# A change to a kernel

A Trainium2 kernel in Tile. Each change is traced through the code before it is run; then its result is given, and at the end why.

## The inputs

From the reference program:

~~~python
D_MODEL = 1024
BATCH = 1
SEQ = 1024
DEPTH = 2
D_BRANCH = D_MODEL
S5_GROUP = 16
S5_GROUPS = D_BRANCH // S5_GROUP
S5_STATE = 64
S5_DT_MIN = 1e-3
S5_DT_MAX = 1e-1
POOL_WINDOWS = (2, 4, 8, 16)
POOL_GROUP = D_BRANCH // len(POOL_WINDOWS)
CONV_EXPAND = 2
D_CONV = CONV_EXPAND * D_MODEL
CONV_WIDTH = 3
N_EVEN = (DEPTH + 1) // 2
N_ODD = DEPTH // 2
RMS_EPS = 1e-6
kernel_name = "hybrid_s5_pool_shortconv_trunk"
~~~

The reference program's inputs, by name, type and shape:

~~~text
x: float32 [1, 1024, 1024]
norm_g: float32 [2, 1024]
final_g: float32 [1024]
ev_w_in: float32 [1, 1024, 4096]
ev_w_out: float32 [1, 2048, 1024]
s5_a_re: float32 [1, 64, 64]
s5_a_im: float32 [1, 64, 64]
s5_log_dt: float32 [1, 64]
s5_b_re: float32 [1, 64, 64, 16]
s5_b_im: float32 [1, 64, 64, 16]
s5_c_re: float32 [1, 64, 16, 64]
s5_c_im: float32 [1, 64, 16, 64]
s5_d: float32 [1, 1024]
s5_w_glu: float32 [1, 1024, 2048]
s5_b_glu: float32 [1, 2048]
pool_w: float32 [1, 4, 256, 256]
pool_scale: float32 [1, 1024]
sc_w_in: float32 [1, 1024, 8192]
sc_conv_w: float32 [1, 3, 2048]
sc_conv_b: float32 [1, 2048]
sc_w_out: float32 [1, 2048, 1024]
~~~

## The kernel

This version passes the check below.

~~~python
import math
from contextlib import ExitStack
import concourse.bass as bass
import concourse.tile as tile
from concourse import mybir
from concourse._compat import with_exitstack
F32 = mybir.dt.float32
F32R = mybir.dt.float32r
I32 = mybir.dt.int32
AF = mybir.ActivationFunctionType
ALU = mybir.AluOpType
P = 128
T = 1024
D = 1024
NK = D // P
NG = 64
NH = 16
NJ = 8
NC = 128
EPS = 1e-6
MAGIC = 12582912.0
HOOK = None
@with_exitstack
def trunk(ctx: ExitStack, tc: tile.TileContext, a: dict, out: bass.AP):
    nc = tc.nc
    ctx.enter_context(tc.manual_schedule())
    cp = ctx.enter_context(tc.tile_pool(name="cp", bufs=1))
    ap_ = ctx.enter_context(tc.tile_pool(name="actp", bufs=1))
    wp = ctx.enter_context(tc.tile_pool(name="wp", bufs=2))
    sp = ctx.enter_context(tc.tile_pool(name="sp", bufs=1))
    dp = ctx.enter_context(tc.tile_pool(name="dp", bufs=1, space=bass.MemoryType.DRAM))
    ps_acc = ctx.enter_context(tc.tile_pool(name="ps_acc", bufs=3, space=bass.MemoryType.PSUM))
    ps_aux = ctx.enter_context(tc.tile_pool(name="ps_aux", bufs=2, space=bass.MemoryType.PSUM))
    V, A, G, PE, S = nc.vector, nc.scalar, nc.gpsimd, nc.tensor, nc.sync
    LD = nc.scalar
    ctr = [0]
    def slot(tag, shape, dtype=F32):
        ctr[0] += 1
        return sp.tile(shape, dtype, tag=tag, name=f"{tag}_{ctr[0]}")
    def blk(t):
        return t.rearrange("p (j c) -> p j c", j=NJ)
    vec = cp.tile([P, 112], F32, name="vec")
    S.dma_start(vec, a["vec"])
    g1, g2, gf, psc, bval, bgate = (vec[:, i * 8 : i * 8 + 8] for i in range(6))
    cw = [vec[:, 48 + 16 * i : 64 + 16 * i] for i in range(3)]
    cb = vec[:, 96:112]
    def acc_tile():
        ctr[0] += 1
        return ps_acc.tile([P, T], F32, tag="acc", name=f"acc_{ctr[0]}")
    def aux_tile():
        ctr[0] += 1
        return ps_aux.tile([P, 512], F32, tag="aux", name=f"aux_{ctr[0]}")
    act = {}
    def act_slot(k, shape):
        ctr[0] += 1
        return ap_.tile(shape, F32R, tag=f"a{k}", name=f"a{k}_{ctr[0]}")
    def act_tiles(k, shape=(T,)):
        t = act_slot(k, [P, 2, *shape])
        act[k] = (t[:, 0], t[:, 1])
        return act[k]
    def split_to(h, l, src, scale=None, e=None):
        if scale is None:
            A.activation(h, src, AF.Copy)
            (e or V).tensor_tensor(out=l, in0=src, in1=h, op=ALU.subtract)
        else:
            A.activation(h, src, AF.Copy, scale=scale)
            V.scalar_tensor_tensor(out=l, in0=src, scalar=scale, in1=h, op0=ALU.mult, op1=ALU.subtract)
    units = []
    class Unit:
        def __init__(self, src, mm, evac=None, cols=T, fetch=None):
            self.src, self.mm, self.evac, self.cols, self.fetch = src, mm, evac, cols, fetch
    def load(u):
        ctr[0] += 1
        u.raw = wp.tile([P, T], F32, tag="raw", name=f"raw_{ctr[0]}")
        LD.dma_start(u.raw[:, : u.cols], u.src)
    def wsplit(u):
        ctr[0] += 1
        u.hi = wp.tile([P, T], F32R, tag="whi", name=f"whi_{ctr[0]}")
        u.lo = wp.tile([P, T], F32R, tag="wlo", name=f"wlo_{ctr[0]}")
        c = u.cols
        split_to(u.hi[:, :c], u.lo[:, :c], u.raw[:, :c])
    def mm_k(u, acc, k, first, last, parts, wk=None):
        h, l = parts
        wk = k if wk is None else wk
        w1 = u.hi[:, wk * P : wk * P + P]
        w2 = u.lo[:, wk * P : wk * P + P]
        for i, (w, x) in enumerate(((w1, h), (w1, l), (w2, h))):
            for n in range(2):
                PE.matmul(acc[:, n * 512 : n * 512 + 512], lhsT=w, rhs=x[:, n * 512 : n * 512 + 512],
                          start=first and i == 0, stop=last and i == 2)
    def spread(work, n):
        done = 0
        for i in range(n):
            upto = (i + 1) * len(work) // n
            yield work[done:upto]
            done = upto
    def mm_full(u, work):
        u.acc = acc_tile()
        places = spread(work, NK - 1)
        for k in range(NK):
            if k:
                for f in next(places):
                    f()
            mm_k(u, u.acc, k, k == 0, k == NK - 1, act[k])
    pre, mids, post = {}, {}, {}
    def at(d, s, f):
        d.setdefault(s, []).append(f)
    def rms_work(sums_of, dst, n):
        nb = n // P
        def small():
            sums = sums_of()
            ps = aux_tile()
            for j in range(nb):
                for i, q in enumerate(sums):
                    PE.matmul(ps[:, j : j + 1], lhsT=q[:, j * P : j * P + P], rhs=ones[:, 0:1],
                              start=i == 0, stop=i == len(sums) - 1)
            av, y, t = (rsm[:, i, :nb] for i in range(3))
            ts(V, av, ps[:, :nb], 1.0 / D, ALU.mult, EPS, ALU.add)
            A.activation(y, av, AF.Sqrt)
            V.reciprocal(y, y)
            tt(V, t, av, y, ALU.mult)
            tt(V, t, t, y, ALU.mult)
            ts(V, t, t, -0.5, ALU.mult, 1.5, ALU.add)
            tt(V, y, y, t, ALU.mult)
            dg = dst().rearrange("p (a b) -> p a b", b=P)
            tt(V, dg, ident.unsqueeze(1).to_broadcast([P, nb, P]), y.unsqueeze(2).to_broadcast([P, nb, P]), ALU.mult)
        def rows():
            dg = dst()
            for i in range(0, n, 512):
                w = min(512, n - i)
                ps = aux_tile()
                PE.matmul(ps[:, :w], lhsT=ones, rhs=dg[:, i : i + w], start=True, stop=True)
                A.activation(dg[:, i : i + w], ps[:, :w], AF.Copy)
        return [small, rows]
    rs = {}
    ud = [dp.tile([P, NJ, NC], F32, name=f"ud{k}") for k in range(NK)]
    yd = [dp.tile([P, NJ, NC], F32, name=f"yd{k}") for k in range(NK)]
    sgad = [dp.tile([P, T], F32, name=f"sgad{k}") for k in range(NK)]
    ybd = [dp.tile([P, T], F32, name=f"ybd{k}") for k in range(NK)]
    hpd = [dp.tile([P, T], F32, name=f"hpd{k}") for k in range(NK)]
    y2d = dp.tile([16, P, T], F32, name="y2d")
    hrd = [dp.tile([P, T], F32, name=f"hrd{k}") for k in range(NK)]
    kd = dp.tile([NG, NH, 15, NH], F32, name="kd")
    con = cp.tile([P, 80], F32, name="con")
    ident = cp.tile([P, P], F32, name="ident")
    ones = cp.tile([P, P], F32, name="ones")
    G.memset(ones, 1.0)
    mask = con[:, 0:16]
    invc = con[:, 16:80]
    sgn = cp.tile([P, 1], F32, name="sgn")
    half_pi = cp.tile([P, 1], F32, name="half_pi")
    G.memset(half_pi, math.pi / 2)
    G.memset(sgn[0:64], 1.0)
    G.memset(sgn[64:128], -1.0)
    rsm = cp.tile([P, 3, 8], F32, name="rsm")
    psch = cp.tile([P, 8], F32, name="psch")
    bgh = cp.tile([P, 8], F32, name="bgh")
    LR = slot("LR", [P, 2, NG, 8])
    lreW = cp.tile([P, 2, 32], F32, name="lreW")
    limW = cp.tile([P, 2, 32], F32, name="limW")
    st1 = cp.tile([P, 2, 32], F32, name="st1")
    st2 = cp.tile([P, 2, 32], F32, name="st2")
    fri = cp.tile([P, 2, NG], F32, name="fri")
    s5 = {}
    def s5_loads_small():
        s5["tmp"] = slot("td0", [P, 32, NG])
        S.dma_start(s5["tmp"][:, 0:4], a["s5s"])
    def s5_loads():
        S.dma_start(ident, a["ident"])
        S.dma_start(con, a["con"])
        s5["P1"] = slot("t3", [P, NG, NH])
        s5["P2"] = slot("t4", [P, NG, NH])
        s5["C1"] = slot("C1", [P, NG, NH])
        S.dma_start(s5["P1"], a["bcat"])
        S.dma_start(s5["P2"], a["bswap"])
        S.dma_start(s5["C1"], a["ccat"])
    def tt(e, o, x, y, op):
        e.tensor_tensor(out=o, in0=x, in1=y, op=op)
    def ts(e, o, x, s1, op0, s2=None, op1=None):
        if s2 is None:
            e.tensor_scalar(out=o, in0=x, scalar1=s1, scalar2=None, op0=op0)
        else:
            e.tensor_scalar(out=o, in0=x, scalar1=s1, scalar2=s2, op0=op0, op1=op1)
    LN2HI = 0.693359375
    LN2LO = -2.12194440e-4
    EXPC = [1.0 / math.factorial(n) for n in range(2, 8)]
    def exp_ops(e, o, x, w):
        xc, k, r, q = w
        ki = q.bitcast(I32)
        ts(e, xc, x, -104.0, ALU.max, 89.0, ALU.min)
        ts(e, k, xc, 1.0 / math.log(2.0), ALU.mult, MAGIC, ALU.add)
        ts(e, k, k, -MAGIC, ALU.add)
        ts(e, r, k, -LN2HI, ALU.mult)
        tt(e, xc, xc, r, ALU.add)
        ts(e, r, k, -LN2LO, ALU.mult)
        tt(e, r, xc, r, ALU.add)
        ts(e, q, r, EXPC[5], ALU.mult, EXPC[4], ALU.add)
        for c in (EXPC[3], EXPC[2], EXPC[1], EXPC[0], 1.0, 1.0):
            tt(e, q, q, r, ALU.mult)
            ts(e, q, q, c, ALU.add)
        e.tensor_copy(o, q)
        ts(e, xc, k, 0.5, ALU.mult, MAGIC, ALU.add)
        ts(e, xc, xc, -MAGIC, ALU.add)
        tt(e, k, k, xc, ALU.subtract)
        for s in (xc, k):
            ts(e, r, s, 127.0, ALU.add, 8388608.0, ALU.mult)
            e.tensor_copy(ki, r)
            tt(e, o, o, q, ALU.mult)
    TWO_PI = 2.0 * math.pi
    C1PI = 6.28125
    C2PI = round((TWO_PI - C1PI) * 2.0**20) / 2.0**20
    C3PI = TWO_PI - C1PI - C2PI
    def cmul(e, ore, oim, ar, ai, br, bi, t):
        tt(e, t, ai, bi, ALU.mult)
        tt(e, ore, ar, br, ALU.mult)
        tt(e, ore, ore, t, ALU.subtract)
        tt(e, t, ai, br, ALU.mult)
        tt(e, oim, ar, bi, ALU.mult)
        tt(e, oim, oim, t, ALU.add)
    def s5_tables():
        e = G
        w = s5["tmp"]
        aR, aI, ldt = w[:, 0], w[:, 1], w[:, 2]
        dt, mag, ang, n, r, ab, sn, cs, lm1, den, rden, t, u = (w[:, i] for i in range(4, 17))
        work = [w[:, i] for i in range(17, 21)]
        tt(e, den, aR, aR, ALU.mult)
        tt(e, t, aI, aI, ALU.mult)
        tt(e, den, den, t, ALU.add)
        V.reciprocal(rden, den)
        exp_ops(e, dt, ldt, work)
        tt(e, ang, aI, dt, ALU.mult)
        ts(e, n, ang, 1.0 / TWO_PI, ALU.mult, MAGIC, ALU.add)
        ts(e, n, n, -MAGIC, ALU.add)
        tt_src = ang
        for c in (C1PI, C2PI, C3PI):
            ts(e, t, n, -c, ALU.mult)
            tt(e, r, tt_src, t, ALU.add)
            tt_src = r
        ts(e, r, r, -3.1415925, ALU.max, 3.1415925, ALU.min)
        A.activation(sn, r, AF.Sin)
        A.activation(ab, r, AF.Abs)
        A.activation(cs, ab, AF.Sin, bias=half_pi, scale=-1.0)
        tt(e, u, aR, dt, ALU.mult)
        exp_ops(e, mag, u, work)
        L = lambda ri, r0, r1: LR[:, ri, :, r0:r1]
        tt(e, LR[:, 0, :, 7], mag, cs, ALU.mult)
        tt(e, LR[:, 1, :, 7], mag, sn, ALU.mult)
        ts(e, lm1, LR[:, 0, :, 7], -1.0, ALU.add)
        tt(e, t, LR[:, 1, :, 7], aI, ALU.mult)
        tt(e, u, lm1, aR, ALU.mult)
        tt(e, u, u, t, ALU.add)
        tt(e, fri[:, 0], u, rden, ALU.mult)
        tt(e, t, lm1, aI, ALU.mult)
        tt(e, u, LR[:, 1, :, 7], aR, ALU.mult)
        tt(e, u, u, t, ALU.subtract)
        tt(e, fri[:, 1], u, rden, ALU.mult)
        tm = w[:, 21:29].rearrange("p a b -> p (a b)")
        tv = lambda m: tm[:, : 64 * m].rearrange("p (g m) -> p g m", m=m)
        bc = lambda x, m: x.to_broadcast([P, NG, m])
        cmul(e, L(0, 6, 7), L(1, 6, 7), L(0, 7, 8), L(1, 7, 8), L(0, 7, 8), L(1, 7, 8), tv(1))
        cmul(e, L(0, 4, 6), L(1, 4, 6), L(0, 6, 8), L(1, 6, 8), bc(L(0, 6, 7), 2), bc(L(1, 6, 7), 2), tv(2))
        cmul(e, L(0, 0, 4), L(1, 0, 4), L(0, 4, 8), L(1, 4, 8), bc(L(0, 4, 5), 4), bc(L(1, 4, 5), 4), tv(4))
        for i in range(2):
            p0 = slice(64 * i, 64 * i + 64)
            g0 = slice(32 * i, 32 * i + 32)
            for pl in range(2):
                e.tensor_copy(lreW[p0, pl], LR[p0, 0, g0, 0])
            ts(e, limW[p0, 0], LR[p0, 1, g0, 0], -1.0, ALU.mult)
            e.tensor_copy(limW[p0, 1], LR[p0, 1, g0, 0])
        s5["K"] = slot("K", [P, NG, NH])
        tt(e, s5["K"], mask.unsqueeze(1).to_broadcast([P, NG, NH]),
           w[:, 3].unsqueeze(2).to_broadcast([P, NG, NH]), ALU.mult)
        ts(e, s5["C1"], s5["C1"], sgn[:, 0:1], ALU.mult)
    def s5_b():
        P1, P2 = s5["P1"], s5["P2"]
        fr = fri[:, 0].unsqueeze(2).to_broadcast([P, NG, NH])
        fi = fri[:, 1].unsqueeze(2).to_broadcast([P, NG, NH])
        B1 = s5["B1"] = slot("B1", [P, NG, NH])
        B2 = s5["B2"] = slot("B2", [P, NG, NH])
        t = slot("t6", [P, NG, NH])
        ts(V, P2, P2, sgn[:, 0:1], ALU.mult, -1.0, ALU.mult)
        tt(V, t, P2, fi, ALU.mult)
        tt(V, B1, P1, fr, ALU.mult)
        tt(V, B1, B1, t, ALU.add)
        t = slot("t6", [P, NG, NH])
        tt(V, t, P1, fi, ALU.mult)
        tt(V, B2, P2, fr, ALU.mult)
        tt(V, B2, B2, t, ALU.subtract)
    IW = P + NH
    def z_ic():
        s5["IC"] = [slot(f"td{i}", [P, 8, IW]) for i in range(2)]
        for t in s5["IC"]:
            A.activation(t[:, :, 0:P], ident.unsqueeze(1).to_broadcast([P, 8, P]), AF.Copy)
    def z_build(k):
        gs = slice(8 * k, 8 * k + 8)
        Z = slot(f"t{2 + k % 2}", [P, 8, NH, NJ])
        t = slot(f"t{4 + k % 2}", [P, 8, NH, 7])
        sh = [P, 8, NH, 7]
        z = Z[:, :, :, 0:7]
        tt(G, t, s5["B2"][:, gs].unsqueeze(3).to_broadcast(sh), LR[:, 1, gs, 1:8].unsqueeze(2).to_broadcast(sh), ALU.mult)
        tt(V, z, s5["B1"][:, gs].unsqueeze(3).to_broadcast(sh), LR[:, 0, gs, 1:8].unsqueeze(2).to_broadcast(sh), ALU.mult)
        A.activation(Z[:, :, :, 7], s5["B1"][:, gs], AF.Copy)
        tt(G, z, z, t, ALU.add)
        A.activation(s5["IC"][k % 2][:, :, P:], s5["C1"][:, gs], AF.Copy)
        s5["Z", k] = Z.rearrange("p g h j -> p g (h j)")
    def t_work(k):
        def piece(g0, g1):
            if g0 == 0:
                s5["M", k] = slot(("t1", "t6")[k % 2], [P, 8, P])
            n = g1 - g0
            ps = aux_tile()
            v = ps[:, : IW * n].rearrange("p (g x) -> p g x", x=IW)
            for g in range(g0, g1):
                PE.matmul(v[:, g - g0], lhsT=s5["Z", k][:, g], rhs=s5["IC"][k % 2][:, g], start=True, stop=True)
            A.activation(s5["M", k][:, g0:g1], v[:, :, 0:P], AF.Copy)
            kk = s5["K"][:, 8 * k + g0 : 8 * k + g1]
            tt(V, kk, kk, v[:, :, P:], ALU.add)
        return [lambda: piece(0, 3), lambda: piece(3, 6), lambda: piece(6, 8)]
    def u_load(k, tag):
        t = slot(tag, [P, 8, NC])
        LD.dma_start(t, ud[k].rearrange("(g h) j c -> (h j) g c", g=8))
        s5["U"][k] = t
    def x_work(k):
        def piece(q):
            W, U = s5["W"], s5["U"][k]
            ps = aux_tile()
            for i in range(4):
                g = 4 * q + i
                PE.matmul(ps[:, i * P : i * P + P], lhsT=s5["M", k][:, g], rhs=U[:, g], start=True, stop=True)
            p0 = slice(64 * (k // 4), 64 * (k // 4) + 64)
            g0 = (k % 4) * 8 + 4 * q
            for ri in range(2):
                o = W[p0, ri, g0 : g0 + 4].rearrange("p a b -> p (a b)")
                if ri:
                    V.tensor_copy(o, ps[64:128])
                else:
                    A.activation(o, ps[0:64], AF.Copy)
        return [lambda: piece(0), lambda: piece(1)]
    def s5_kd():
        z = slot("t9", [P, 8, 112])
        V.memset(z, 0.0)
        S.dma_start(kd.rearrange("g h s x -> (g h) (s x)")[:, 128:240].rearrange("(p e) x -> p e x", e=8), z)
        for j in range(NJ):
            S.dma_start(kd[:, :, j, :].rearrange("g h x -> h g x"), s5["K"][j::NJ])
    def s5_scan():
        W = s5["W"]
        for c in range(1, NC):
            tt(G, st1, W[:, :, :, c - 1], lreW, ALU.mult)
            tt(G, st2, W[:, ::-1, :, c - 1], limW, ALU.mult)
            tt(G, W[:, :, :, c], W[:, :, :, c], st1, ALU.add)
            tt(G, W[:, :, :, c], W[:, :, :, c], st2, ALU.add)
    def y_prep(k):
        gs = slice(8 * k, 8 * k + 8)
        sh = [P, 8, 8, NH]
        Mo = slot(f"t{4 + k % 2}", sh)
        t = slot("t6", sh)
        for ri, dst in ((1, t), (0, Mo)):
            tt(G, dst, s5["C2" if ri else "C1"][:, gs].unsqueeze(2).to_broadcast(sh),
               LR[:, ri, gs, :].unsqueeze(3).to_broadcast(sh), ALU.mult)
        tt(G, Mo, Mo, t, ALU.add)
        s5["Mo", k] = Mo.rearrange("p g i x -> p g (i x)")
        Sq = slot(f"t{2 + k % 2}", [P, 8, NC])
        p0 = slice(64 * (k // 4), 64 * (k // 4) + 64)
        g0 = (k % 4) * 8
        for ri in range(2):
            A.activation(Sq[64 * ri : 64 * ri + 64], s5["W"][p0, ri, g0 : g0 + 8], AF.Copy)
        s5["Sq", k] = Sq
        u_load(k, f"t{8 - k % 2}")
    def mi_load(pk):
        Mi = slot(f"td{pk % 2}", [P, 16, P])
        for j in range(NJ):
            v = kd[16 * pk : 16 * pk + 16, :, j : j + 8, :]
            LD.dma_start(Mi[j::NJ], v.rearrange("g h s x -> h g (s x)"))
        s5["Mi", pk] = Mi
    def y_work(k):
        def piece(q):
            U, Mo, Sq, Mi = s5["U"][k], s5["Mo", k], s5["Sq", k], s5["Mi", k // 2]
            if q == 0:
                s5["Y", k] = slot(f"B{1 + k % 2}", [P, 8, NC])
                s5["gt"] = slot("K", [P, 2, 512])
            Y, w = s5["Y", k], s5["gt"][:, q]
            ps = aux_tile()
            for i in range(4):
                g = 4 * q + i
                PE.matmul(ps[:, i * P : i * P + P], lhsT=Mi[:, 8 * (k % 2) + g], rhs=U[:, g], start=True, stop=False)
                PE.matmul(ps[:, i * P + 1 : i * P + P], lhsT=Mo[:, g], rhs=Sq[:, g, 0 : NC - 1], start=False, stop=True)
            A.activation(w, ps, AF.Square)
            ts(V, w, w, 0.044715, ALU.mult, 1.0, ALU.add)
            tt(V, w, w, ps, ALU.mult)
            A.activation(w, w, AF.Tanh, scale=math.sqrt(2.0 / math.pi))
            V.scalar_tensor_tensor(out=Y[:, 4 * q : 4 * q + 4].rearrange("p a b -> p (a b)"), in0=w, scalar=1.0,
                                   in1=ps, op0=ALU.add, op1=ALU.mult)
        return [lambda: piece(0), lambda: piece(1)]
    def y_store(k):
        dst = yd[k].rearrange("(g h) j c -> h j g c", g=8)
        for i in range(NJ):
            S.dma_start(dst[:, NJ - 1 - i], s5["Y", k][NH * i : NH * i + NH])
    def evac_ua(m):
        def f(u):
            t = slot("t0", [P, T])
            tt(V, t, u.acc, rs["t"], ALU.mult)
            S.dma_start(ud[m].rearrange("p j c -> p (j c)"), t)
        return f
    def silu2(g, acc, th=None):
        th = acc if th is None else th
        tt(V, g, acc, rs["t"], ALU.mult)
        A.activation(th, g, AF.Tanh, scale=0.5)
        V.scalar_tensor_tensor(out=g, in0=th, scalar=1.0, in1=g, op0=ALU.add, op1=ALU.mult)
    def evac_ga(m):
        def f(u):
            g = slot("t0", [P, T])
            silu2(g, u.acc)
            S.dma_start(sgad[m], g)
        return f
    def shift_add(o, x, s):
        tt(V, o[:, s * P :], x[:, s * P :], x[:, : T - s * P], ALU.add) if s < 8 else None
        ob, xb = blk(o), blk(x)
        tt(V, ob[:, 0:s, 1:], xb[:, 0:s, 1:], xb[:, 8 - s : 8, 0 : P - 1], ALU.add)
        V.tensor_copy(ob[:, 0:s, 0:1], xb[:, 0:s, 0:1])
    pl = {}
    def evac_ub(m):
        gi, kk = m // 2, m % 2
        def f(u):
            w = 2 << gi
            x = slot(f"t{kk}", [P, T])
            tt(V, x, u.acc, rs["t"], ALU.mult)
            cur = x
            for lv in range(gi + 1):
                o = slot(f"t{2 + lv % 2}", [P, T])
                shift_add(o, cur, 1 << lv)
                cur = o
            p = slot("t4", [P, T])
            V.scalar_tensor_tensor(out=p, in0=cur, scalar=1.0 / w, in1=x, op0=ALU.mult, op1=ALU.subtract)
            iv = invc[:, 16 * gi : 16 * gi + 16].rearrange("p (j c) -> p j c", c=2)
            pb, xb, cbk = blk(p), blk(x), blk(cur)
            tt(V, pb[:, :, 0:2], cbk[:, :, 0:2], iv, ALU.mult)
            tt(V, pb[:, :, 0:2], pb[:, :, 0:2], xb[:, :, 0:2], ALU.subtract)
            if kk == 0:
                pl["h"] = slot("td0", [P, 2, T], F32R)
                pl["l"] = slot("td1", [P, 2, T], F32R)
            split_to(pl["h"][:, kk], pl["l"][:, kk], p)
        return f
    def evac_gb(m):
        def f(u):
            g = slot(f"t{5 + m % 2}", [P, T])
            silu2(g, u.acc, slot("t7", [P, T]))
            pl["g", m % 2] = g
        return f
    def mm_pool(u, work):
        u.accs = []
        for d in range(2):
            acc = acc_tile()
            for k in range(2):
                mm_k(u, acc, k, k == 0, k == 1, (pl["h"][:, k], pl["l"][:, k]), wk=2 * d + k)
            u.accs.append(acc)
    def evac_pool(gi):
        def f(u):
            for d in range(2):
                m = 2 * gi + d
                y = slot("t8" if d == 0 else "t4", [P, T])
                V.scalar_tensor_tensor(out=y, in0=u.accs[d], scalar=psch[:, m : m + 1], in1=pl["g", d],
                                       op0=ALU.mult, op1=ALU.mult)
                S.dma_start(ybd[m], y)
        return f
    D_ = {}
    def fetch(name, m, tags, src):
        def f():
            t = D_[name, m] = slot(tags[m % len(tags)], [P, T])
            LD.dma_start(t, src(m))
        return f
    def evac_fb(m):
        def f(u):
            x = D_["x", m]
            tt(V, x, u.acc, x, ALU.add)
            S.dma_start(hpd[m], x)
        return f
    HB = ("LR", "B1", "B2", "C1", "C2", "K", "t7", "t8")
    H0, H1 = slice(0, 512), slice(512, T)
    PARTS = {1: ("A11", "B11"), 6: ("S2", "T2"), 7: ("S3", "T3"), 5: ("S1", "T1"),
             2: ("A12", "B21"), 4: ("A22", "T4"), 3: ("S4", "B22")}
    ORDER = (1, 6, 7, 5, 2, 4, 3)
    op_ = {}
    def op_tiles(name):
        if name in ("B11", "T2"):
            if name == "B11":
                op_["big"] = slot("big", [P, 4, 4, 512], F32R)
            i = 0 if name == "B11" else 2
            op_[name] = (op_["big"][:, i], op_["big"][:, i + 1])
        elif name == "B21":
            op_[name] = tuple(slot(f"td{i}", [P, 4, 512], F32R) for i in range(2))
        else:
            i = 2 * ("T3", "T1", "T4", "B22").index(name)
            op_[name] = (act_slot(i, [P, 4, 512]), act_slot(i + 1, [P, 4, 512]))
    def op_split(name, k, src, scale=None, e=None):
        if k == 0:
            op_tiles(name)
        h, l = op_[name]
        split_to(h[:, k], l[:, k], src, scale, e)
    wring, bring = [0], [0, None]
    class Pair:
        def __init__(self, i, src, name, out, late, fetch=None):
            self.i, self.src, self.name, self.out, self.late, self.fetch = i, src, name, out, late, fetch
            self.bank, self.w, self.done = {}, {}, set()
        def load(self):
            self.raw = []
            for j in range(2):
                ctr[0] += 1
                t = slot(f"t{j}", [P, T]) if self.i % 2 else wp.tile([P, T], F32, tag="raw", name=f"raw_{ctr[0]}")
                LD.dma_start(t, self.src[j])
                self.raw.append(t)
            r0, r1 = self.raw
            self.a = {"A11": r0[:, H0], "A12": r0[:, H1], "A21": r1[:, H0], "A22": r1[:, H1]}
        def sums(self, i):
            if i not in (6, 7, 3):
                return
            a = self.a
            if i == 6:
                st = slot(f"t{2 + self.i % 2}", [P, 2, 512])
                a["S1"], a["S2"] = st[:, 0], st[:, 1]
                tt(G, a["S1"], a["A21"], a["A22"], ALU.add)
                tt(G, a["S2"], a["S1"], a["A11"], ALU.subtract)
            elif i == 7:
                a["S3"] = a["A11"]
                tt(G, a["S3"], a["A11"], a["A21"], ALU.subtract)
            else:
                a["S4"] = a["S2"]
                tt(G, a["S4"], a["A12"], a["S2"], ALU.subtract)
        def split(self, i):
            ctr[0] += 1
            t = wp.tile([P, 2, 512], F32R, tag=("whi", "wlo")[wring[0] % 2], name=f"ws_{ctr[0]}")
            wring[0] += 1
            self.w[i] = t
            split_to(t[:, 0], t[:, 1], self.a[PARTS[i][0]])
        def mm(self, i):
            if bring[0] % 2 == 0:
                bring[1] = acc_tile()
            bank = self.bank[i] = bring[1][:, (H0, H1)[bring[0] % 2]]
            bring[0] += 1
            h, l = op_[PARTS[i][1]]
            w = self.w[i]
            for k in range(4):
                w1, w2 = w[:, 0, k * P : k * P + P], w[:, 1, k * P : k * P + P]
                for j, (wt, x) in enumerate(((w1, h), (w1, l), (w2, h))):
                    PE.matmul(bank, lhsT=wt, rhs=x[:, k], start=k == 0 and j == 0, stop=k == 3 and j == 2)
        def post(self, i):
            bk = self.bank[i]
            if i == 1:
                self.o = [self.out(0), None]
                A.activation(self.o[0][:, H0], bk, AF.Copy)
            elif i == 6:
                tt(V, self.o[0][:, H1], self.o[0][:, H0], bk, ALU.add)
                if 2 in self.done:
                    self.first()
            elif i == 2:
                if 6 in self.done:
                    self.first()
            elif i == 7:
                self.o[1] = self.out(1)
                tt(V, self.o[1][:, H0], self.o[0][:, H1], bk, ALU.add)
            elif i == 5:
                tt(V, self.o[1][:, H1], self.o[1][:, H0], bk, ALU.add)
                tt(V, self.o[0][:, H1], self.o[0][:, H1], bk, ALU.add)
            elif i == 4:
                tt(V, self.o[1][:, H0], self.o[1][:, H0], bk, ALU.add)
                if self.fetch:
                    self.fetch()
            else:
                tt(V, self.o[0][:, H1], self.o[0][:, H1], bk, ALU.add)
            self.done.add(i)
            return self.late(self.o) if i == 3 else []
        def first(self):
            tt(V, self.o[0][:, H0], self.o[0][:, H0], self.bank[2], ALU.add)
    START = [(0, 1), (1, 1), (0, 2), (1, 2), (0, 6), (1, 6), (0, 7), (1, 7), (0, 5), (1, 5), (0, 4), (0, 3), (1, 4), (1, 3)]
    def run_pairs(pairs, work, pework, tail):
        seq = [(pairs[p], i) for p, i in START] + [(p, i) for p in pairs[2:] for i in ORDER]
        n = len(seq)
        later = []
        loads = {seq.index((p, 3)) - 1: pairs[p.i + 2] for p in pairs[:-2]}
        for t, (p, i) in enumerate(seq):
            for f in work.get(t, []):
                f()
            if t + 2 < n:
                seq[t + 2][0].split(seq[t + 2][1])
            if t + 4 < n:
                seq[t + 4][0].sums(seq[t + 4][1])
            if t:
                q, j = seq[t - 1]
                later += q.post(j)
            for f in tail.get(t - n + 7, []):
                f()
            for f in later[:2]:
                f()
            later = later[2:]
            if t in loads:
                loads[t].load()
            for f in pework.get(t, []):
                f()
            if HOOK: HOOK(f"{p.name}.{i}", t, nc)
            p.mm(i)
        def finish():
            q, j = seq[-1]
            for f in later + q.post(j):
                f()
        return finish
    def begin_pairs(pairs):
        for p, i in START[:2]:
            pairs[p].split(i)
    def glu_pair(m):
        def out(j):
            t = slot(HB[m] if j else ("t9", "t6")[m % 2], [P, T])
            if j:
                D_["ya", m] = t
            return t
        def fetch():
            D_["sga", m] = slot(f"t{4 + m % 2}", [P, T])
            LD.dma_start(D_["sga", m], sgad[m])
        def late(o):
            s, y = D_["sga", m], o[1]
            return [
                lambda: A.activation(o[0], o[0], AF.Tanh, bias=bgh[:, m : m + 1], scale=0.5),
                lambda: V.scalar_tensor_tensor(out=s, in0=o[0], scalar=1.0, in1=s, op0=ALU.add, op1=ALU.mult),
                lambda: V.scalar_tensor_tensor(out=y, in0=y, scalar=bval[:, m : m + 1], in1=s,
                                               op0=ALU.add, op1=ALU.mult),
            ]
        return Pair(m, (glu[8 + m], glu[m]), ("glu", m), out, late, fetch)
    ss2 = {}
    def evac_fa(m):
        def f(u):
            x = D_["hp", m]
            h = D_["h", m] = slot(HB[m], [P, T])
            tt(V, h, u.acc, x, ALU.add)
            S.dma_start(hrd[m], h)
            if m == 0:
                ss2["a"] = slot("t6", [P, T])
                A.activation(ss2["a"], h, AF.Square)
            else:
                q = slot(f"t{4 + m % 2}", [P, T])
                A.activation(q, h, AF.Square)
                tt(G, ss2["a"], ss2["a"], q, ALU.add)
        return f
    def fa_half(m, hs):
        u, x = units[idx["fa", m]], D_["hp", m]
        if hs is H0:
            D_["h", m] = slot(HB[m], [P, T])
            if m == 6:
                ss2["q"] = slot("t9", [P, 2, 512])
        h, q = D_["h", m], ss2["q"][:, m % 2]
        tt(V, h[:, hs], u.acc[:, hs], x[:, hs], ALU.add)
        A.activation(q, h[:, hs], AF.Square)
        tt(V, ss2["a"][:, hs], ss2["a"][:, hs], q, ALU.add)
        if hs is H1:
            S.dma_start(hrd[m], h)
    def mm_halves(hs):
        def f(u, work):
            places = spread(work, 15)
            us = [units[idx["fa", m]] for m in (6, 7)]
            for i, u in enumerate(us):
                if hs is H0:
                    u.acc = acc_tile()
                for k in range(NK):
                    if i or k:
                        for g in next(places):
                            g()
                    h, l = act[k]
                    w1, w2 = u.hi[:, k * P : k * P + P], u.lo[:, k * P : k * P + P]
                    for j, (w, x) in enumerate(((w1, h), (w1, l), (w2, h))):
                        PE.matmul(u.acc[:, hs], lhsT=w, rhs=x[:, hs], start=k == 0 and j == 0, stop=k == NK - 1 and j == 2)
        return f
    H_ = {}
    def x_pair(i):
        def late(v):
            H_["t"] = [None, None]
            c = H_["c"]
            def start(j):
                t = H_["t"][j] = slot(HB[2 + j], [P, T])
                n = 2 * i + j
                A.activation(t, v[j], AF.Identity, bias=cb[:, n : n + 1], scale=cw[2][:, n : n + 1])
            def tap(j, s):
                n = 2 * i + j
                t, w = H_["t"][j], cw[2 - s][:, n : n + 1]
                tb, vb = blk(t), blk(v[j])
                V.scalar_tensor_tensor(out=t[:, s * P :], in0=v[j][:, : T - s * P], scalar=w, in1=t[:, s * P :],
                                       op0=ALU.mult, op1=ALU.add)
                V.scalar_tensor_tensor(out=tb[:, 0:s, 1:], in0=vb[:, 8 - s :, 0 : P - 1], scalar=w, in1=tb[:, 0:s, 1:],
                                       op0=ALU.mult, op1=ALU.add)
            return [lambda: tt(G, v[1], v[1], c[1], ALU.mult), lambda: tt(V, v[0], v[0], c[0], ALU.mult),
                    lambda: start(0), lambda: tap(0, 1), lambda: tap(0, 2),
                    lambda: start(1), lambda: tap(1, 1), lambda: tap(1, 2)]
        return late
    def g_pair(i):
        def late(g):
            def one(j):
                th = slot(f"t{4 + j}", [P, T])
                A.activation(th, g[j], AF.Tanh, scale=0.5)
                V.scalar_tensor_tensor(out=g[j], in0=th, scalar=1.0, in1=g[j], op0=ALU.add, op1=ALU.mult)
                tt(G, H_["t"][j], H_["t"][j], g[j], ALU.mult)
            return [lambda: one(0), lambda: None, lambda: one(1)]
        return late
    def b_pair(i):
        def late(b):
            def one(j):
                tt(V, b[j], b[j], H_["t"][j], ALU.mult)
                S.dma_start(y2d[2 * i + j], b[j])
            return [lambda: one(0), lambda: one(1)]
        return late
    SC = (("c", 32, lambda i: lambda o: [], ("t9", HB[0])), ("x", 0, x_pair, ("t6", HB[1])),
          ("g", 48, g_pair, (HB[4], HB[5])), ("b", 16, b_pair, (HB[6], HB[7])))
    def sc_pair(i, j):
        key, base, kind, tags = SC[j]
        def out(r):
            if r == 0:
                H_[key] = [None, None]
            t = H_[key][r] = slot(tags[r], [P, T])
            return t
        return Pair(4 * i + j, (scin[base + 2 * i], scin[base + 2 * i + 1]), (key, i), out, kind(i))
    J_ = {}
    POOL_M = (1, 3, 5)
    def y2_load(half, n0, n1):
        if n0 == 0:
            J_["raw"] = slot("big", [P, 16, 512])
        LD.dma_start(J_["raw"][:, n0:n1], y2d[n0:n1, :, 512 * half : 512 * half + 512].rearrange("n p t -> p n t"))
    def y2_split(half, n, src=None):
        if n % 2 == 0:
            act_tiles(n // 2, (2, 512))
        h, l = act[n // 2]
        split_to(h[:, n % 2], l[:, n % 2], J_["raw"][:, n] if src is None else src, 0.5)
    def mm_j(m, kk, half):
        def f(u, work):
            if kk == 0:
                J_["acc"] = acc_tile()
            acc = u.acc = J_["acc"]
            places = spread(work, 3)
            for k in range(8):
                if k in (2, 4, 6):
                    for g in next(places):
                        g()
                n = kk * 8 + k
                h, l = act[n // 2]
                w1, w2 = u.hi[:, k * P : k * P + P], u.lo[:, k * P : k * P + P]
                for i, (w, x) in enumerate(((w1, h), (w1, l), (w2, h))):
                    PE.matmul(acc[:, 0:512], lhsT=w, rhs=x[:, n % 2], start=n == 0 and i == 0, stop=n == 15 and i == 2)
        return f
    def fetch_j(m, half):
        def f():
            t = J_["h", m] = slot(f"t{m % 2}", [P, 512])
            LD.dma_start(t, hrd[m][:, 512 * half : 512 * half + 512])
        return f
    def evac_j(m, half):
        def f(u):
            if m == 0 and half == 0:
                J_["td"] = slot("td0", [P, 4, 512])
            if m % 2 == 0:
                if half and m == 6:
                    J_["o", half, 3] = J_["td"][:, 0:2]
                else:
                    J_["o", half, m // 2] = slot(f"t{2 + 4 * half + m // 2}", [P, 2, 512])
            o = J_["o", half, m // 2][:, m % 2]
            tt(V, o, u.acc[:, 0:512], J_["h", m], ALU.add)
            q = J_["td"][:, 3 if m == 0 else 2]
            A.activation(q, o, AF.Square)
            if half and m in POOL_M:
                A.activation(o, o, AF.Copy, scale=gf[:, m : m + 1])
            if 0 < m < 7:
                tt(V, J_["td"][:, 3], J_["td"][:, 3], q, ALU.add)
        return f
    def j_rms():
        def sums():
            J_["rs"] = slot("rs", [P, 512])
            return [J_["td"][:, 3], J_["td"][:, 2]]
        return rms_work(sums, lambda: J_["rs"], 512)
    def j_norm(half, m, e=None):
        o = J_["o", half, m // 2][:, m % 2]
        if e is None:
            V.scalar_tensor_tensor(out=o, in0=o, scalar=gf[:, m : m + 1], in1=J_["rs"], op0=ALU.mult, op1=ALU.mult)
        else:
            tt(e, o, o, J_["rs"], ALU.mult)
        S.dma_start(out[m, :, 512 * half : 512 * half + 512], o)
    win, wout, glu, scin, scout, pw = a["win"], a["wout"], a["glu"], a["scin"], a["scout"], a["pw"]
    U_ = units.append
    idx = {}
    units_names = []
    def add(name, u):
        units_names.append(name)
        idx[name] = len(units)
        units.append(u)
    for m in range(8):
        add(("ua", m), Unit(win[m], mm_full, evac_ua(m)))
    ga = lambda m: add(("ga", m), Unit(win[8 + m], mm_full, evac_ga(m)))
    for m in range(2):
        ga(m)
    for gi in range(4):
        for m in (2 * gi, 2 * gi + 1):
            add(("ub", m), Unit(win[16 + m], mm_full, evac_ub(m)))
        for m in (2 * gi, 2 * gi + 1):
            add(("gb", m), Unit(win[24 + m], mm_full, evac_gb(m)))
        add(("pool", gi), Unit(pw[gi], mm_pool, evac_pool(gi), cols=512))
    for m in range(2, 8):
        ga(m)
    for m in range(8):
        add(("fb", m), Unit(wout[8 + m], mm_full, evac_fb(m),
                            fetch=fetch("x", m, ("t9", "rs"), lambda m: a["xT"][m])))
    glu_pairs = [glu_pair(m) for m in range(8)]
    for m in range(8):
        half = {6: H0, 7: H1}.get(m)
        add(("fa", m), Unit(wout[m], mm_halves(half) if half else mm_full, None if half else evac_fa(m),
                            fetch=fetch("hp", m, ("t2", "t3"), lambda m: hpd[m]) if m < 7 else None))
    sc_pairs = [sc_pair(i, j) for i in range(8) for j in range(4)]
    for half in range(2):
        for m in range(8):
            add(("j", half, m, 0), Unit(scout[m], mm_j(m, 0, half)))
            add(("j", half, m, 1), Unit(scout[8 + m], mm_j(m, 1, half), evac_j(m, half), fetch=fetch_j(m, half)))
    s5["U"] = {}
    def w_alloc():
        s5["W"] = slot("big", [P, 2, 32, NC])
    def at_mid(s, work):
        mids.setdefault(s, []).extend(work)
    at(pre, 4, s5_b)
    UT = ("t7", "t8", "t9")
    at(pre, 5, lambda: (z_ic(), z_build(0), z_build(1), u_load(0, UT[0])))
    at(pre, 6, w_alloc)
    for k in range(8):
        s = 6 + k // 2
        t, x = t_work(k), x_work(k - 1) if k else [lambda: None] * 2
        b = [lambda k=k: z_build(k + 2)] if k < 6 else []
        n = [lambda k=k: u_load(k + 1, UT[(k + 1) % 3])] if k < 7 else []
        at_mid(s, [*n, t[0], x[0], t[1], x[1], t[2], *b])
    at_mid(9, x_work(7))
    at(pre, 10, s5_kd)
    at(post, 9, s5_scan)
    def c2_load():
        s5["C2"] = slot("C2", [P, NG, NH])
        S.dma_start(s5["C2"], a["cswap"])
        ts(G, s5["C2"], s5["C2"], -1.0, ALU.mult)
    ysteps = [idx["ga", 3] + i for i in range(4)] + [idx["fb", 1] + i for i in range(4)]
    at(pre, 11, c2_load)
    for k in range(8):
        at(pre, ysteps[k] - 1, lambda k=k: y_prep(k))
        if k % 2 == 0:
            at(pre, ysteps[k] - 1, lambda k=k: mi_load(k // 2))
        at_mid(ysteps[k], y_work(k))
        at(pre, ysteps[k] + 1, lambda k=k: y_store(k))
    def yb_load(k):
        D_["yb", k] = slot(("t9", "t1", "t2", "t4", "t8")[k % 5], [P, T])
        LD.dma_start(D_["yb", k], ybd[k])
    def next_yb():
        for k in range(NK):
            if k == 0:
                for i in range(2, 5):
                    yb_load(i)
            if 0 < k < 4:
                yb_load(k + 4)
            h, l = act_tiles(k)
            split_to(h, l, D_["yb", k])
    def y_load():
        for k in (0, 4, 1, 5, 2, 6, 3, 7):
            D_["y", k] = slot(HB[k], [P, T])
            S.dma_start(D_["y", k], yd[k].rearrange("p j c -> p (j c)"))
    def tmps():
        D_["tmp"] = [slot(f"t{4 + i}", [P, 2, 512]) for i in range(2)]
    def tmp(k):
        return D_["tmp"][k // 2][:, k % 2]
    def y_ops(k):
        y0, y1 = D_["y", k], D_["y", k + 4]
        return [
            lambda: (op_split("B11", k, y0[:, H0], 0.5), tt(G, tmp(k), y1[:, H1], y0[:, H1], ALU.subtract)),
            lambda: (op_split("B21", k, y1[:, H0], 0.5), tt(V, y0[:, H0], y0[:, H0], tmp(k), ALU.add)),
            lambda: (op_split("T2", k, y0[:, H0], 0.5), tt(G, y0[:, H1], y1[:, H1], y0[:, H0], ALU.subtract)),
            lambda: tt(G, y1[:, H0], y1[:, H0], y0[:, H0], ALU.subtract),
        ]
    def next_ya(ks):
        for k in ks:
            h, l = act_tiles(k)
            split_to(h, l, D_["ya", k], 0.25)
    at(post, idx["fb", 0] - 1, next_yb)
    units[idx["fb", 0] - 1].fetch = lambda: [yb_load(k) for k in range(2)]
    f7 = idx["fb", 7]
    at(pre, f7 - 2, y_load)
    at(pre, f7 - 1, tmps)
    for k in range(4):
        at_mid(f7 - 1 + k // 2, [lambda k=k, i=i: y_ops(k)[i]() for i in range(4)])
    at(pre, f7, lambda: (glu_pairs[0].load(), glu_pairs[1].load()))
    at(post, f7, lambda: begin_pairs(glu_pairs))
    glu_work = {0: [lambda: units[f7].evac(units[f7])]}
    for k in range(4):
        at(glu_work, k // 2, lambda k=k: op_split("T3", k, tmp(k), 0.5))
        at(glu_work, 2 + k // 2, lambda k=k: op_split("T1", k, D_["y", k][:, H1], 0.5))
        at(glu_work, 4 + k // 2, lambda k=k: op_split("T4", k, D_["y", k + 4][:, H0], 0.5))
        at(glu_work, 7 + k // 2, lambda k=k: op_split("B22", k, D_["y", k + 4][:, H1], 0.5))
    fa0 = idx["fa", 0]
    def first_of(s):
        load(units[s])
        load(units[s + 1])
    glu_tail = {1: [lambda: first_of(fa0)], 4: [lambda: next_ya((0, 1))], 5: [lambda: next_ya((2, 3))],
                6: [lambda: wsplit(units[fa0])]}
    f6, f7a = idx["fa", 6], idx["fa", 7]
    def h_part(k, hs):
        h = D_["h", k]
        V.scalar_tensor_tensor(out=h[:, hs], in0=h[:, hs], scalar=g2[:, k : k + 1], in1=rs["t"][:, hs],
                               op0=ALU.mult, op1=ALU.mult)
    def h_b11(k):
        h_part(k, H0)
        op_split("B11", k, D_["h", k][:, H0])
    def h_b21(k):
        h_part(k + 4, H0)
        op_split("B21", k, D_["h", k + 4][:, H0], e=G if k % 2 else V)
    def h_diff(k):
        V.scalar_tensor_tensor(out=tmp(k), in0=D_["h", k + 4][:, H1], scalar=g2[:, k + 4 : k + 5],
                               in1=D_["h", k][:, H1], op0=ALU.mult, op1=ALU.subtract)
    def h_t2(k):
        b = D_["h", k][:, H0]
        tt(V if k % 2 else G, tmp(k), tmp(k), rs["t"][:, H1], ALU.mult)
        tt(V, b, b, tmp(k), ALU.add)
        op_split("T2", k, b)
    def h_t1(k):
        h_part(k + 4, H1)
        tt(G, D_["h", k][:, H1], D_["h", k + 4][:, H1], D_["h", k][:, H0], ALU.subtract)
    def h_t4(k):
        tt(G, D_["h", k + 4][:, H0], D_["h", k + 4][:, H0], D_["h", k][:, H0], ALU.subtract)
    def h_gain():
        for k in range(4):
            h = D_["h", k][:, H1]
            A.activation(h, h, AF.Copy, scale=g2[:, k : k + 1])
    def rs_new():
        rs["t"] = slot("rs", [P, T])
    rms2 = [rms_work(lambda hs=hs: [ss2["a"][:, hs]], lambda hs=hs: rs["t"][:, hs], 512) for hs in (H0, H1)]
    at(pre, f6, fetch("hp", 7, ("t2", "t3"), lambda m: hpd[m]))
    at_mid(f6, [lambda: None] * 3 + [lambda: (sc_pairs[0].load(), sc_pairs[1].load())] + [lambda: None] * 2 + [h_gain]
           + [lambda: None] * 2 + [lambda: fa_half(6, H0)] + [lambda: None] * 5)
    at(pre, f7a, lambda: (rs_new(), fa_half(7, H0)))
    at_mid(f7a, [lambda: None] * 3 + [lambda: (rms2[0][0](), tmps(), h_diff(0), h_diff(1))] + [lambda: None] * 4
           + [lambda: (fa_half(6, H1), h_diff(2), begin_pairs(sc_pairs))] + [lambda: None] * 2
           + [lambda: (rms2[0][1](), [h_b11(k) for k in range(4)])] + [lambda: None] * 3)
    sc_work = {0: [lambda: fa_half(7, H1), lambda: h_diff(3)], 1: []}
    for k in range(4):
        at(sc_work, k // 2, lambda k=k: h_b21(k))
        at(sc_work, 4, lambda k=k: h_t2(k))
        at(sc_work, 5, lambda k=k: op_split("T3", k, tmp(k)))
        at(sc_work, 6, lambda k=k: h_t1(k))
        at(sc_work, 7, lambda k=k: op_split("T1", k, D_["h", k][:, H1]))
        at(sc_work, 7, lambda k=k: h_t4(k))
        at(sc_work, 8, lambda k=k: op_split("T4", k, D_["h", k + 4][:, H0]))
        at(sc_work, 9, lambda k=k: op_split("B22", k, D_["h", k + 4][:, H1]))
    sc_pe = {1: [rms2[1][0]], 3: [rms2[1][1]]}
    jA, jB = idx["j", 0, 0, 0], idx["j", 1, 0, 0]
    sc_tail = {1: [lambda: first_of(jA)],
               2: [lambda: [y2_load(0, n, n + 2) for n in range(0, 14, 2)]],
               4: [lambda: [y2_split(0, n) for n in range(4)]],
               5: [lambda: [y2_split(0, n) for n in range(4, 8)]],
               6: [lambda: wsplit(units[jA])]}
    at(pre, jA + 3, lambda: [y2_load(1, n, n + 4) for n in range(0, 16, 4)])
    at(post, jB - 2, lambda: [y2_split(1, n) for n in range(8)])
    at(post, jB - 1, lambda: [y2_split(1, n) for n in range(8, 16)])
    at_mid(jB + 1, j_rms())
    for m in range(8):
        at(pre, jB + 3 + m, lambda m=m: j_norm(0, m))
    xs = slot("big", [P, NK, T])
    for i in range(3):
        ctr[0] += 1
        u = units[i]
        if i < 2:
            u.raw = wp.tile([P, T], F32, tag="raw", name=f"raw_{ctr[0]}")
            u.hi = wp.tile([P, T], F32R, tag="whi", name=f"whi_{ctr[0]}")
            u.lo = wp.tile([P, T], F32R, tag="wlo", name=f"wlo_{ctr[0]}")
        else:
            u.raw, u.hi, u.lo = slot("t0", [P, T]), slot("t1", [P, T], F32R), slot("td1", [P, T], F32R)
    def x_in(k, n0=0, n1=T):
        S.dma_start(xs[:, k, n0:n1], a["xT"][k, :, n0:n1])
    def w_in(i, c0, c1):
        S.dma_start(units[i].raw[:, c0:c1], win[i, :, c0:c1])
    def x_split(k, n0=0, n1=T):
        h, l = act_tiles(k) if n0 == 0 else act[k]
        g = g1[:, k : k + 1]
        A.activation(h[:, n0:n1], xs[:, k, n0:n1], AF.Copy, scale=g)
        V.scalar_tensor_tensor(out=l[:, n0:n1], in0=xs[:, k, n0:n1], scalar=g, in1=h[:, n0:n1],
                               op0=ALU.mult, op1=ALU.subtract)
    def w_split(i, c0, c1):
        u = units[i]
        split_to(u.hi[:, c0:c1], u.lo[:, c0:c1], u.raw[:, c0:c1])
    ssq = slot("t8", [P, T])
    def sq_x(k):
        if k == 0:
            A.activation(ssq, xs[:, k], AF.Square)
        else:
            q = slot(f"t{6 + k % 2}", [P, T])
            A.activation(q, xs[:, k], AF.Square)
            tt(V, ssq, ssq, q, ALU.add)
    warm = cp.tile([P, 1], F32, name="warm")
    A.activation(warm, ones[:, 0:1], AF.Tanh)
    wps = aux_tile()
    for i in range(14):
        PE.matmul(wps[:, 0:P], lhsT=ones, rhs=ones, start=True, stop=True)
    x_in(0, 0, 512)
    w_in(0, 0, 256)
    x_in(0, 512, T)
    x_in(1)
    w_in(1, 0, 256)
    w_in(2, 0, 256)
    x_in(2)
    s5_loads_small()
    for kp in range(1, 4):
        for i in range(3):
            w_in(i, 256 * kp, 256 * kp + 256)
        for k in (2 * kp + 1, 2 * kp + 2):
            if k < 8:
                x_in(k)
    s5_loads()
    x_split(0, 0, 512)
    w_split(0, 0, 256)
    x_split(0, 512, T)
    w_split(1, 0, 256)
    w_split(2, 0, 256)
    x_split(1)
    x_split(2)
    for kp in range(1, 4):
        for i in range(3):
            w_split(i, 256 * kp, 256 * kp + 256)
        for k in (2 * kp + 1, 2 * kp + 2):
            if k < 8:
                x_split(k)
            sq_x(k - 3)
    for k in range(6, 8):
        sq_x(k)
    for i in range(3, 5):
        load(units[i])
    ts(V, psch, psc, 0.5, ALU.mult)
    ts(V, bgh, bgate, 0.5, ALU.mult)
    for i in range(3):
        units[i].acc = acc_tile()
    rs["t"] = slot("rs", [P, T])
    s5_tables()
    rw = rms_work(lambda: [ssq], lambda: rs["t"], T)
    for k in range(NK):
        if k >= 6:
            rw[k - 6]()
        for i in range(3):
            mm_k(units[i], units[i].acc, k, k == 0, k == NK - 1, act[k])
    wsplit(units[3])
    def steps(s0, s1, first):
        for s in range(s0, s1):
            u = units[s]
            if s + 1 < s1:
                wsplit(units[s + 1])
            if s + 2 < s1:
                load(units[s + 2])
            if u.fetch:
                u.fetch()
            if s == s0:
                first()
            elif units[s - 1].evac:
                units[s - 1].evac(units[s - 1])
            for f in pre.get(s, []):
                f()
            if HOOK: HOOK(s, units_names[s], nc)
            u.mm(u, mids.get(s, []))
            for f in post.get(s, []):
                f()
    N = len(units)
    steps(3, fa0, lambda: [units[i].evac(units[i]) for i in range(3)])
    end = run_pairs(glu_pairs, glu_work, {}, glu_tail)
    next_ya((4, 5))
    steps(fa0, jA, lambda: (end(), next_ya((6, 7))))
    end2 = run_pairs(sc_pairs, sc_work, sc_pe, sc_tail)
    for n in range(8, 12):
        y2_split(0, n)
    def first_j():
        end2()
        for n in range(12, 16):
            y2_split(0, n, H_["b"][n - 14][:, H0] if n > 13 else None)
    steps(jA, N, first_j)
    units[N - 1].evac(units[N - 1])
    for f in j_rms():
        f()
    for m in (0, 1, 2, 4, 3, 6, 7, 5):
        j_norm(1, m, G if m in POOL_M else None)
def kernel(**inputs):
    import numpy as np
    import concourse.bacc as bacc
    from concourse.bass_utils import run_bass_kernel_spmd
    x = {k: np.asarray(v) for k, v in inputs.items()}
    f32 = np.float32
    def units_of(w):
        k, m = w.shape
        return np.ascontiguousarray(w.reshape(k // P, P, m // P, P).transpose(2, 1, 0, 3)).reshape(m // P, P, k)
    def cols(v):
        return v.reshape(-1, P).T
    A_, B_ = x["s5_a_re"][0], x["s5_a_im"][0]
    both = lambda m: np.concatenate([m, m], axis=0)
    pgh = lambda m: m.transpose(1, 0, 2)
    bre, bim = pgh(x["s5_b_re"][0]), pgh(x["s5_b_im"][0])
    cre, cim = x["s5_c_re"][0].transpose(2, 0, 1), x["s5_c_im"][0].transpose(2, 0, 1)
    ngp = np.zeros((P, 4, NG), f32)
    ngp[:, 0] = both(A_.T)
    ngp[:, 1] = both(B_.T)
    ngp[:, 2] = x["s5_log_dt"][0][None, :]
    ngp[:, 3] = np.repeat(x["s5_d"][0].reshape(NG, NH).T, NJ, axis=0)
    con = np.zeros((P, 80), f32)
    for h in range(NH):
        con[h * NJ + NJ - 1, h] = 1.0
    for gi in range(4):
        for j in range(NJ):
            for c in range(2):
                con[:, 16 + 16 * gi + 2 * j + c] = f32(1.0) / f32(min(8 * c + j + 1, 2 << gi))
    bglu = x["s5_b_glu"][0]
    vec = np.concatenate(
        [cols(x["norm_g"][0]), cols(x["norm_g"][1]), cols(x["final_g"]), cols(x["pool_scale"][0]),
         cols(bglu[:D]), cols(bglu[D:])]
        + [cols(x["sc_conv_w"][0][i]) for i in range(3)] + [cols(x["sc_conv_b"][0])], axis=1)
    xt = x["x"][0].reshape(NC, NJ, D).transpose(2, 1, 0).reshape(NK, P, T)
    arrays = {
        "xT": xt,
        "vec": vec,
        "con": con,
        "ident": np.eye(P, dtype=f32),
        "s5s": ngp,
        "bcat": np.concatenate([bre, bim], axis=0),
        "bswap": np.concatenate([bim, bre], axis=0),
        "ccat": np.concatenate([cre, cim], axis=0),
        "cswap": np.concatenate([cim, cre], axis=0),
        "win": units_of(x["ev_w_in"][0]),
        "wout": np.concatenate([units_of(x["ev_w_out"][0][:D]), units_of(x["ev_w_out"][0][D:])], axis=0),
        "glu": units_of(x["s5_w_glu"][0]),
        "pw": x["pool_w"][0].reshape(4, 2, P, 2, P).transpose(0, 2, 3, 1, 4).reshape(4, P, 512),
        "scin": units_of(x["sc_w_in"][0]),
        "scout": np.concatenate([units_of(x["sc_w_out"][0][:D]), units_of(x["sc_w_out"][0][D:])], axis=0),
    }
    arrays = {k: np.ascontiguousarray(v) for k, v in arrays.items()}
    nc = bacc.Bacc("TRN2", target_bir_lowering=False, num_devices=1)
    aps = {k: nc.dram_tensor(f"in_{k}", v.shape, mybir.dt.from_np(v.dtype), kind="ExternalInput").ap()
           for k, v in arrays.items()}
    out = nc.dram_tensor("out_t", (NK, P, T), F32, kind="ExternalOutput").ap()
    with tile.TileContext(nc) as tc:
        trunk(tc, aps, out)
    r = run_bass_kernel_spmd(nc, [{f"in_{k}": v for k, v in arrays.items()}], core_ids=[0])
    got = r.results[0]["out_t"]
    return np.ascontiguousarray(got.reshape(D, NJ, NC).transpose(2, 1, 0)).reshape(1, T, D)
~~~

## The check

Each version is built for the chip and then run in the instruction-level simulator with its race detector on. The run must end, and the outputs must be finite and agree with the reference within bounds. A version can fail by a data race, a semaphore race, a deadlock, NaN or inf, wrong values, a read of memory that it has not written, or a refusal by the build. The simulator fills memory that was never written with NaN and refuses most reads of bytes that still belong to an earlier tile. Tile gives a tile its slot at its first write; tiles of one tag take their slots in the order in which the code first writes them, while other ready work may be reordered; a deadlock over slots is found when the kernel is built. The race detector takes semaphore waits and drains, with what follows from them, as order. Queue order serves between TensorE's matmuls and transposes, except in the row-tile case below; on another engine it does not order a compute instruction's write after an earlier compute instruction's read, whatever the distance. It also counts as data races, when nothing orders them, two engines on one PSUM bank and 32-partition quadrant, reads included; two matmuls from different row tiles of one tiling mode into one bank and quadrant; and two Pool instructions in which different Q7 cores both read or both write the same 16 partitions, the cores being counted from each operand's start partition. A wait on an engine's compute instruction covers its earlier compute instructions. Most reads of SBUF or PSUM bytes last written under another tensor's name are refused, padding included.

## Change 1, to the kernel above

~~~diff
--- before.py
+++ after.py
@@ -496,7 +496,7 @@
             op_tiles(name)
         h, l = op_[name]
         split_to(h[:, k], l[:, k], src, scale, e)
-    wring, bring = [0], [0, None]
+    wring, bring = [0], [0, [None] * 3]
     class Pair:
         def __init__(self, i, src, name, out, late, fetch=None):
             self.i, self.src, self.name, self.out, self.late, self.fetch = i, src, name, out, late, fetch
@@ -532,9 +532,10 @@
             self.w[i] = t
             split_to(t[:, 0], t[:, 1], self.a[PARTS[i][0]])
         def mm(self, i):
-            if bring[0] % 2 == 0:
-                bring[1] = acc_tile()
-            bank = self.bank[i] = bring[1][:, (H0, H1)[bring[0] % 2]]
+            r = bring[0] % 6
+            if r < 3:
+                bring[1][r] = acc_tile()
+            bank = self.bank[i] = bring[1][r % 3][:, (H0, H1)[r // 3]]
             bring[0] += 1
             h, l = op_[PARTS[i][1]]
             w = self.w[i]
~~~

### Trace

1. Hunk one: `bring = [0], [0, None]` becomes a counter plus a list of three tile references. Hunk two, in `Pair.mm`: with `r = bring[0] % 6`, tiles are taken at r = 0, 1, 2 and written in half H0; at r = 3, 4, 5 the same three tiles are written in half H1. Touched: tag "acc" of `ps_acc` (bufs=3, [P,1024] F32, 4 KiB, two banks per tile). Shapes, operands and the aux pool are unchanged.

2. Space and legality. Three acc tiles occupy 6 banks and two aux tiles 2 banks, giving 8 as before. Each half is 512 fp32, one 2 KiB bank, so each group still has its own bank. The Trainium skill's PSUM page says `first_mm` clears only the bank it writes, on the quadrants written. A `start` in H1 therefore cannot clear bits in H0. This closes.

3. First trips in glu. t=0, 1, 2 take tiles X0, X1, X2 in H0; t=3, 4, 5 write H1 of X0, X1, X2; t=6 asks for a new tile. The fb7 accumulator is evacuated by `glu_work[0]` before t=0's matmuls, so three slots become free.

4. Does the late read of `bank[2]` outlive its slot? START puts (1,2) at t=3, in X0's H1. `first()` for pair 1 runs when its product 6 is posted. That product is t=5, and `q.post(j)` for it is emitted in iteration t=6, before `p.mm(i)`. X0's last reader therefore precedes the first write of the tile taken at t=6. Pair 0's `bank[2]` is t=2, read in iteration 5. The slot wait points backwards only; no cycle here.

5. Middle trip. At counter 24 a new tile needs the slot of the one taken at 18, whose H1 was written at 21 and posted in iteration 22. From pair 2 on, ORDER runs 1,6,7,5,2,4,3, so 6 is done before 2 and no read is deferred past the next iteration. This closes.

6. Last trips in glu. Eight pairs of seven give 56 products, counters 0 to 55. Counter 48 starts a round: 48–50 H0, 51–53 H1. Counter 54 has r=0 and takes a tile, call it Y0; 55 has r=1 and takes Y1. Both have H0 written and nothing in H1. The tile of 50 and 53 becomes free after its post. The counter stands at 56. Under the old code 56 was even, so every tile was complete at this boundary; now it is not a multiple of 6.

7. Who next uses Y0 and Y1? `bring` is never reset between `run_pairs(glu_pairs, ...)` and `run_pairs(sc_pairs, ...)`. In sc, counter 56 has r=2 and takes a tile. Counter 57 has r=3, evaluating `bring[1][0][:, H1]`, which is Y0; 58 writes H1 of Y1. The last accesses of Y0 and Y1 therefore lie in the sc phase, and both tiles stay live across the whole fa phase.

8. Can fa run with one acc slot? fa0 takes the slot left from counter 50. fa1 to fa5 each call `acc_tile()` after `units[s - 1].evac(units[s - 1])` is emitted, so serial reuse of one slot could proceed if any free slot serves. At fa6, `mm_halves(H0)` loops over both units and runs `u.acc = acc_tile()` for each: fa6's tile takes the remaining slot, then fa7's needs another.

9. What could release one? fa6's accumulator is still written in H1 by the second `mm_halves` step and read by `fa_half(6, H1)`, both after fa7's first H0 matmul. Y0 and Y1 are written by sc matmuls at 57 and 58, later still on the same TensorE stream under `manual_schedule()`. Fa7's first matmul thus waits for releases that depend on matmuls queued behind it. That is a cycle with no exit. If slots instead rotate strictly, fa1 or fa2 would already want Y0's or Y1's slot and the same cycle would close sooner.

10. Weighing. Bank layout and in-phase reuse hold. The carried partial round at 56 mod 6 = 2 pins two of three acc slots through fa, where two accumulators must coexist. Four live tiles against three slots hold on every schedule. Should releases instead be forced at reallocation, the write at 57 would land in bytes belonging to another tile, a less likely face of the same fault. The forecast is a slot deadlock found when the kernel is built.

Verdict before the run: it deadlocks (chance of passing: 3 in 100).

### Result

The version deadlocked.

~~~text
DeadlockException: Deadlock detected!
Tile acc_641_5984 (needed by I-5985, InstMatmult from kernel.py::668) is waiting for a slot of tag 'acc' of pool 'ps_acc' (bufs=3); all of that tag's slots are held by acc_587_5513, acc_590_5533, acc_634_5947.
If the tiles on a line above must be live at the same time, raise bufs= for their tag or give some of them another tag.
  line 1132, in kernel: with tile.TileContext(nc) as tc:
~~~

## Trying a fix

Steps 6 to 9 found it: acc_587_5513 and acc_590_5533 fit Y0 and Y1, taken at counters 54 and 55; acc_634_5947 fits fa6, and the waiting acc_641_5984 fits fa7. Each `run_pairs` must begin a fresh round, so `bring[0]` is reset there.

~~~diff
--- before.py
+++ after.py
@@ -577,4 +577,5 @@
         n = len(seq)
         later = []
+        bring[0] = 0
         loads = {seq.index((p, 3)) - 1: pairs[p.i + 2] for p in pairs[:-2]}
         for t, (p, i) in enumerate(seq):
~~~

The first sc product now has r=0 and takes a new tile, so Y0 and Y1 end with their posts in glu and fa has three slots. `fa_half(7, H1)` precedes the first sc matmul. The sc phase makes 224 products, again leaving two tiles with only H0 used, but nothing writes them later and `end2()` reads them before j's first matmul. Three slots and eight banks stay as they are. The remaining risk is a fault in sc that the deadlock hid. Chance of passing: 95 in 100.

The patched version passed the check.

The run confirms that resetting the counter removes the slot deadlock and that it hid no other fault in the sc phase that the check finds; the patched version was not run on a chip. The patch cures the fault and keeps the three-tile rotation. It gives up only the round carried across the boundary. In the forecast, "`end2()` reads them" holds for product 223 only: product 222 is posted inside `run_pairs`, at t = 223. Likewise "end with their posts in glu" holds for Y0 only: product 55, in Y1, is posted by `end()` in fa0's step, still before fa0's first matmul.

## Why change 1 failed

A tile keeps its slot until its last use, and a wait for a slot must be met by work that does not stand behind the waiting matmul on TensorE. The rule comes from `bufs=3` on `ps_acc`, from the slot wait in the build's message and from `manual_schedule()`, which keeps TensorE's matmuls in the order written. Before the change the period was 2 and glu's 56 products are even, so no tile was left half used when the fa units began.

On a chip. The build stops while the instructions are being ordered, so no program exists and nothing reaches a chip.

The trace in hindsight. The forecast was right. Step 6 decided it: 56 products leave the six-cycle at 2. Steps 7 to 9 follow the two half-used tiles across fa, and they hold. The result settles the two hedges: step 9's "If slots instead rotate strictly" did not apply, since a tile that is likely fa6's did get a slot; step 10's "bytes belonging to another tile" never arose, because the build stopped first. The patched version passed with the counter reset at the phase boundary, which bears out the carried remainder as the fault.

To carry over. When a change lengthens the cycle in which a persistent counter hands out parts of a tile, take the counter's value at the end of each phase modulo the new cycle. If the counter is carried on, a remainder keeps live every tile whose other part a later phase will write, and such tiles must be added to the slots that the code between needs.
